# A change to a kernel

A Trainium2 kernel in raw Bass. Each change is traced through the code before it is run; then its result is given, and at the end why.

## The inputs

From the reference program:

~~~python
D_MODEL = 1024
BATCH = 1
SEQ = 512
DEPTH = 2
HEAD_DIM = 64
RET_HEADS = 4
FOX_HEADS = 4
RWKV_HEADS = 4
RET_W = RET_HEADS * HEAD_DIM
FOX_W = FOX_HEADS * HEAD_DIM
RWKV_W = RWKV_HEADS * HEAD_DIM
RET_CHUNK = 128
FOX_BLOCK = 128
ROPE_BASE = 10000.0
DECAY_LORA = 64
AAA_LORA = 64
GATE_LORA = 128
N_BRANCH = 3
D_FF = -(-(8 * D_MODEL) // (3 * 256)) * 256
NORM_EPS = 1e-6
RET_GN_EPS = 1e-5
RWKV_GN_EPS = 64e-5
RET_COLS = 4 * RET_W
FOX_COLS = 3 * FOX_W + FOX_HEADS
RWKV_COLS = 3 * RWKV_W + DECAY_LORA + AAA_LORA + GATE_LORA
GATE_COLS = N_BRANCH * D_MODEL
IN_COLS = RET_COLS + FOX_COLS + RWKV_COLS + GATE_COLS
DEPTH_2 = 1
ATTN_GROUPS = ((128, 1), (512, 4), (2048, 16))
N_ATTN_GROUPS = 3
HEADS_PER_GROUP = 8
HEAD_DIM_A = 64
ATTN_GROUP_WIDTH = HEADS_PER_GROUP * HEAD_DIM_A
ATTN_QKV_WIDTH = N_ATTN_GROUPS * ATTN_GROUP_WIDTH
DN_HEADS = 8
DN_HEAD_DIM = 128
DN_WIDTH = DN_HEADS * DN_HEAD_DIM
CONV_WIDTH = 4
CHUNK = 64
N_EXPERT_GROUPS = 4
TOP_K = 2
EPS = 1e-6
def setup_inputs(seed=0):
    out = dict(first_inputs(seed))
    for name, value in second_inputs(seed + 1).items():
        if name != "x":
            out[name + "_2"] = value
    return out
def setup_inputs(seed=0):
    import zlib
    import numpy as np
    out = dict(_drawn_inputs(seed))
    spreads = {}
    factors = {'ret_gn': 3.438,
     'fox_q_norm': 5.379,
     'fox_k_norm': 4.541,
     'rwkv_k_k': 31.509,
     'rwkv_k_a': 3.261,
     'rwkv_gn': 3.997,
     'q_norm_2': 8.0,
     'k_norm_2': 8.0,
     'dn_out_norm_2': 11.366,
     'b_router_group_2': 23.037,
     'b_router_expert_2': 40.654,
     'norm_ple_2': 39.681,
     'norm_ffn_2': 3.813}
    for name, (base, spread) in spreads.items():
        noise = np.random.default_rng([zlib.crc32(name.encode()), seed]).standard_normal(out[name].shape)
        drawn = base * np.exp(spread * noise) if base else spread * noise
        out[name] = __import__('jax').numpy.asarray(drawn.astype(out[name].dtype))
    for name, factor in factors.items():
        out[name] = (out[name] * factor).astype(out[name].dtype)
    return out
~~~

## The kernel

This version passes the check below. Parts that the changes do not touch are left out, as marked.

~~~python
import numpy as np
from contextlib import ExitStack, contextmanager
import concourse.bass as bass
from concourse import mybir
F32 = mybir.dt.float32
F32R = mybir.dt.float32r
ACT = mybir.ActivationFunctionType
ALU = mybir.AluOpType
AX = mybir.AxisListType
P = 128
S = 512
NT = S // P
D = 1024
DC = D // P
LAYERS = 2
HD = 64
# ... lines 17 to 24 left out
BASE = 16
# ... lines 26 to 96 left out
    at = dict(also) if also else {}
    n = 0
    for k in names:
        at[k] = sb[:, n:n + widths[k]]
        n += widths[k]
    for j, k in enumerate([*SCALARS, *LANES]):
        at[k] = at["scalars"][:, j:j + 1]
# ... lines 104 to 107 left out
    at, n = {}, 0
    for k, w in widths.items():
        at[k] = (n, n + w)
# ... lines 111 to 123 left out
        self.sem, self.total, self.base = sems(name), total, 0
# ... lines 125 to 129 left out
        self.base = self.total
    def up(self, n=1):
        self.total += n
        return self.sem, n
    def at(self, n):
        return self.sem, self.base + n
# ... lines 136 to 144 left out
        self.dve, self.act, self.after = dve, act, after
        self.rows, self.turns, self.free = rows, turns, free
# ... lines 147 to 151 left out
        self.first, self.used_up, self.free_at, self.before, self.due = None, 0, 0, None, None
# ... lines 153 to 159 left out
        self.pieces, self.blocks, self.units = [], [], []
        self.end = self.released = 0
        self.landed = [Mark(sems, f"flow_landed_{n}") for n in range(RAW_SLOTS)]
        self.heads, self.rests, self.products, self.emptied = (
            sems(f"flow_{n}") for n in ("heads", "rests", "products", "emptied"))
# ... lines 165 to 173 left out
    def block(self, dst, src, mark, used=(), first=None, slots=()):
# ... lines 175 to 183 left out
        u.start, u.end = self.end, self.end + u.ticks
        self.end = u.end
# ... lines 186 to 191 left out
        segments, before, on_bank, on_slot = 0, [], {}, {}
# ... lines 193 to 210 left out
        self.before = before
        split, last = [], -8
# ... lines 213 to 228 left out
    def act(self, t):
        self.run("act", t)
    def dve(self, t):
        self.run("dve", t)
    def loads(self):
        sp = self.nc.sync
        for dst, src, landed, used, first in self.blocks:
# ... lines 236 to 316 left out
        self.nc, self.sems, self.ps, self.flow, self.base_chunk = nc, sems, ps, flow, base_chunk
# ... lines 318 to 320 left out
        self.dve_chain, self.act_chain = Chain(nc.vector, Mark(sems, "dve_chain")), Chain(nc.scalar, Mark(sems, "act_chain"))
    def marks(self, *names):
        for n in names:
            if n not in self.signals:
                self.signals[n] = self.signals[GOES_ON[n]] if n in GOES_ON else Mark(self.sems, n)
            self.signals[n].begin()
        return [self.signals[n] for n in names]
    def at(self, name, chunk, shape, dt=F32):
        return self.nc.alloc_sbuf_tensor_at(name, [P, *shape], dt, offset=self.base_chunk + int(chunk * 2048))
# ... lines 330 to 332 left out
    nc, ps, flow, pe, v, a = k.nc, k.ps, k.flow, k.pe, k.v, k.a
    kept, squared, var, log, rstd, scaled, gated, halves = k.marks(
        "ln_kept", "ln_squared", "ln_var", "ln_log", "ln_rstd", "ln_scaled", "ln_gated", "ln_heads")
# ... lines 336 to 379 left out
    nc, ps, flow, pe, v, a, const = k.nc, k.ps, k.flow, k.pe, k.v, k.a, k.const
    turned, v_tok, weighted, th, y = k.turned, k.v_tok, k.turned, k.ret_th, k.y_ret
    values, kept, swapped, sines, step, gate = k.marks(
        "ret_values", "ret_kept", "ret_swapped", "ret_sines", "ret_turned", "ret_gate")
    scores, decayed, applied = k.marks("ret_scores", "ret_decayed", "ret_applied")
    units = [(2 * j + b, kt) for j in range(2) for kt in range(NT) for b in range(2)]
# ... lines 386 to 388 left out
    attn = k.unit_of[l, "ret"]
# ... lines 390 to 467 left out
def fox(k, l, proj, t0, ticks):
    H = 4
    nc, ps, flow, pe, v, a, const = k.nc, k.ps, k.flow, k.pe, k.v, k.a, k.const
    v_tok, z, e, lf, c_tok, rows, gain8 = k.v_tok, k.fox_z, k.fox_e, k.fox_lf, k.c_tok, k.fox_rows, k.gain8
# ... lines 472 to 474 left out
    forgets, scaled, by_token, values, v_kept, minus_abs, exped, logged, log_f, sums, copied = k.marks(
        "forget_rows", "forget_scaled", "forget_tokens", "fox_values", "fox_v_kept", "forget_abs", "forget_exp", "forget_log",
        "forget_log_f", "forget_sums", "forget_copied")
    mask_made, = k.marks("causal_mask_made")
    squared, qk_sums, qk_log, rstd, normed_qk = k.marks("fox_squared", "fox_qk_sums", "fox_qk_log", "fox_rstd", "fox_qk")
    rows_made, minus_made, logits, masked, topped, exps, totals, normed, turned, kept, applied, y_kept, halves = k.marks(
        "fox_rows", "fox_minus_c", "fox_logits", "fox_masked", "fox_top", "fox_exps", "fox_total", "fox_normed", "fox_turned",
        "fox_kept", "fox_applied", "fox_y_kept", "fox_heads")
    units = [(2 * j + b, i) for j in range(2) for i in range(NT) for b in range(2)]
# ... lines 484 to 693 left out
def rwkv_inputs(k, l, at):
    nc, ps, flow, pe, v, a, const = k.nc, k.ps, k.flow, k.pe, k.v, k.a, k.const
# ... lines 696 to 700 left out
    shift, mixed, halved, squashed, spread, made, gates, ready = k.marks(
# ... lines 702 to 704 left out
    turned, tokens, csums, copied, centred, exps, used, values, kept, ready2 = k.marks(
# ... lines 706 to 834 left out
    def tensor_part():
# ... lines 836 to 861 left out
        pe.wait_ge(*tokens.at(2))
# ... lines 863 to 868 left out
        pe.wait_ge(*used.at(2))
# ... lines 870 to 878 left out
    return ready2, kept
def rwkv_pairs(k, l, ready2, v_kept, at):
    nc, ps, flow, pe, v, a, const = k.nc, k.ps, k.flow, k.pe, k.v, k.a, k.const
# ... lines 882 to 888 stand in the diff
        pe.wait_ge(*v_kept.at(2))
        for g, (src, _, j) in enumerate(turns):
            if g >= 2:
                pe.wait_ge(*tokens.at(g - 1))
            for n in range(NT):
                last = nc.tensor.transpose(ps[4 + g % 2][:, n * P:(n + 1) * P], src[:, j * NT + n, :], const["ident"])
            last.then_inc(*turned.up())
            if g == 1:
                flow.pe(at(.1))
        for u0 in range(0, 16, 2):
            two = [(u, HD * (u % 2), units[u][1] // 2 * NT + units[u][0]) for u in (u0, u0 + 1)]
            n, h0 = units[u0]
            if u0 >= 4:
                pe.wait_ge(*masked.at(u0 - 2))
            for q, m in enumerate((bt, kt)):
                for u, b, jn in two:
                    last = nc.tensor.matmul(ps[u % 4][:, q * 256:(q + 1) * 256], m[b:b + HD, jn, :],
                                            ar[b:b + HD, jn, :, :], start=True, stop=True)
                    if q == 1:
                        last.then_inc(*pairs.up())
            flow.pe(at(.2 + .8 * (u0 + 2) / 16))
    def vector_part():
        flow.dve(at(.1))
        mask = const["before_upto"].unsqueeze(1).to_broadcast([P, 2, 256])
        for u in range(16):
            v.wait_ge(*pairs.at(u + 1))
            nc.vector.tensor_tensor(g_all[:, u, :].rearrange("p (a n) -> p a n", a=2),
                                    ps[u % 4][:, :].rearrange("p (a n) -> p a n", a=2), mask, ALU.mult).then_inc(*masked.up())
            flow.dve(at(.2 + .8 * (u + 1) / 16))
    def scalar_part():
        flow.act(at(0))
        for g, (_, dst, j) in enumerate(turns):
# ... lines 921 to 952 stand in the diff
        nc.vector.tensor_tensor(products, left, right, ALU.mult).then_inc(*steps.up())
        v.wait_ge(*steps.at(2 * j + 1))
        ins = nc.vector.tensor_tensor(to, to, products, ALU.add)
        if j < BASE - 2:
            ins.then_inc(*steps.up())
# ... lines 958 to 984 stand in the diff
        return at(.6 * x)
    def then(stage, s=0):
# ... lines 987 to 989 left out
    def some(s):
        return slice(s * HALF, (s + 1) * HALF)
# ... lines 992 to 994 left out
        return bank[r, u % HALF * 32:u % HALF * 32 + 32]
    def kept_bank(bank, r):
# ... lines 997 to 1002 stand in the diff
        g.wait_ge(*cleared.at(1))
        nc.gpsimd.memset(solved[:, 0:BASE * BASE:BASE + 1], 1.0).then_inc(*cleared.up())
        for m in whole[0:2]:
# ... lines 1006 to 1024 stand in the diff
                    last = nc.tensor.matmul(at_unit(bank, r, u), TT[r, u, :], halves(X[r, u:u + 1, :], 0), start=True, stop=True)
            last.then_inc(*update.up())
            for u in units(s):
                for r, bank in zip(sides, banks(3 + 2 * s)):
                    last = nc.tensor.matmul(at_unit(bank, r, u), X[r, u, :], halves(TT[r, u:u + 1, :], 1), start=True, stop=True)
            last.then_inc(*update_t.up())
        for s in range(SETS):
            flow.pe(then(2, s))
            pe.wait_ge(*inverse.at(s + 1))
            for u in units(s):
                for r, bank in zip(sides, banks(s)):
                    last = nc.tensor.matmul(at_unit(bank, r, u), upper[r, u, r], T[r, u, 0:32], start=True, stop=True)
            last.then_inc(*times.up())
        for s in range(SETS):
            flow.pe(then(3, s))
            pe.wait_ge(*kept.at(SETS + s + 1))
            pe.wait_ge(*inverse_t.at(s + 1))
# ... lines 1042 to 1044 left out
            last.then_inc(*update.up())
# ... lines 1046 to 1050 left out
        for s in range(SETS):
            flow.pe(then(4, s))
            pe.wait_ge(*inverse.at(SETS + s + 1))
            for u in units(s):
                c0 = u % HALF * H
                last = nc.tensor.matmul(ps[3 + s][high, c0:c0 + H], upper[low, u, high], T[low, u, :], start=True, stop=True)
            last.then_inc(*times.up())
        for s in range(SETS):
# ... lines 1059 to 1061 left out
            for u in units(s):
                c0 = u % HALF * H
# ... lines 1064 to 1066 left out
    def vector_part():
        for s in range(SETS):
            flow.dve(then(1, .5 + s))
            v.wait_ge(*update.at(s + 1))
            for r, bank in zip(sides, banks(2 + 2 * s)):
                left = halves(T[r, some(s), :], 0)
                ins = nc.vector.tensor_tensor(left, left, kept_bank(bank, r).rearrange("p u (two b) -> p u two b", two=2), ALU.add)
            ins.then_inc(*inverse.up())
            v.wait_ge(*update_t.at(s + 1))
            for r, bank in zip(sides, banks(3 + 2 * s)):
                right = halves(TT[r, some(s), :], 1)
                ins = nc.vector.tensor_tensor(right, right, kept_bank(bank, r).rearrange("p u (two b) -> p u two b", two=2), ALU.add)
            ins.then_inc(*inverse_t.up())
        for s in range(SETS):
            flow.dve(then(3, .5 + s))
            v.wait_ge(*update.at(SETS + s + 1))
            nc.vector.tensor_copy(T[32:64, some(s), 0:32], kept_bank(banks(2 + 2 * s)[0], slice(32, 64))).then_inc(*inverse.up())
            v.wait_ge(*update_t.at(SETS + s + 1))
            for r, bank in zip((slice(0, 32), slice(64, 96)), banks(3 + 2 * s)):
                ins = nc.vector.tensor_copy(TT[r, some(s), 32:64], kept_bank(bank, r))
            ins.then_inc(*inverse_t.up())
        flow.dve(then(5))
        v.wait_ge(*inverse_t.at(2 * SETS))
# ... lines 1090 to 1095 stand in the diff
            a.wait_ge(*times.at(s + 1))
            for r, bank in zip(sides, banks(s)):
                for b in range(2):
                    last = nc.scalar.activation(X[r, some(s), 32 * b:32 * b + 16], kept_bank(bank, r)[:, :, 16 * b:16 * b + 16],
                                                ACT.Copy, scale=const[f"rows_4_{b}"][r])
            last.then_inc(*kept.up())
        a.wait_ge(*cleared.at(6))
        for s in range(SETS):
            flow.act(then(2, .5 + s))
            a.wait_ge(*times.at(SETS + s + 1))
            for r, bank in zip(sides, banks(s)):
                last = nc.scalar.activation(Y[r, some(s), 0:32], kept_bank(bank, r), ACT.Copy, scale=const["rows_5"][r])
            last.then_inc(*kept.up())
        for s in range(SETS):
            flow.act(then(4, .5 + s))
            a.wait_ge(*times.at(2 * SETS + s + 1))
            nc.scalar.activation(X[sides[1], some(s), :], ps[3 + s][sides[1], :].rearrange("p (u n) -> p u n", n=H),
                                 ACT.Copy).then_inc(*kept.up())
        flow.act(then(5))
        a.wait_ge(*inverse_t.at(2 * SETS))
        nc.scalar.activation(upper[sides[0], :, 0:H], TT[sides[0], :, :], ACT.Copy).then_inc(*corner.up())
        for s in range(SETS):
            flow.act(then(5, .5 + s))
            a.wait_ge(*corners.at(s + 1))
# ... lines 1120 to 1127 stand in the diff
    return corner
def rwkv_scan(k, l, corner, at, norm):
    nc, ps, flow, pe, v, a, const = k.nc, k.ps, k.flow, k.pe, k.v, k.a, k.const
    ar, g_all, b_tok, k_tok, v_tok, z, u0, u1, fz, y = (k.ar, k.g_all, k.b_tok, k.k_tok, k.rw_v_tok, k.z, k.u0, k.u1, k.fz, k.y_rwkv)
    state, rhs, rhs_kept, solved, solved_kept, updates, outputs, added = k.marks(
# ... lines 1133 to 1136 left out
    def tensor_part():
        flow.pe(at(0))
        pe.wait_ge(*corner.at(4))
        for n in range(NT):
# ... lines 1141 to 1143 left out
            def update(b, j):
# ... lines 1145 to 1220 left out
FOX_UNIT, RWKV_UNIT, GATE_UNIT = 8, 14, 22
TABLES_1A = ["cos", "sin", "decay", "rot", "causal"]
TABLES_1B = ["head_mean", "head_sum", "upto", "before_upto", "centre"]
def first_memory(k, widths):
    at = k.at
# ... lines 1226 to 1240 left out
    k.sq, k.part = at("sq", 27, (2, S)), at("part", 29, (S,))
# ... lines 1242 to 1244 left out
    k.v_tok, k.turned, k.y_ret = at("v_tok", 55, (NT, 256)), at("turned", 57, (4, S)), at("y_ret", 61, (2, S))
# ... lines 1246 to 1253 left out
    k.b_tok, k.k_tok, k.rw_v_tok = (flat[:, m * 1024:(m + 1) * 1024].rearrange("p (n c) -> p n c", c=256) for m in range(3))
    k.bt, k.kt, k.ar = at("bt", 33, (8, P)), at("kt", 35, (8, P)), at("ar", 37, (8, 2, P))
    k.rw_gate, k.bonus, k.mx, k.rw_th = at("rw_gate", 41, (2, S)), at("bonus", 43, (2, S)), at("mx", 45, (8, S)), at("rw_th", 53, (2, S))
# ... lines 1257 to 1263 stand in the diff
    k.ff_head, k.ff_rest = at("ff_head", 33, (FC, S), F32R), at("ff_rest", 55, (FC, S), F32R)
def norm_steps(k, n, gain):
    nc, pe, v, a = k.nc, k.pe, k.v, k.a
    sq, part = (k.sq, k.part) if n < 5 else (k.sq_end, k.part_end)
# ... lines 1268 to 1273 left out
    def vector_part(c):
        if c == 1:
            v.wait_ge(*k.squares.at(8 * n + 2))
            nc.vector.tensor_tensor(part[:, :], sq[:, 0, :], sq[:, 1, :], ALU.add).then_inc(*k.parts.up())
        if c >= 2:
            v.wait_ge(*k.squares.at(8 * n + c + 1))
            v.wait_ge(*k.parts.at(7 * n + c - 1))
            nc.vector.tensor_tensor(part[:, :], part[:, :], sq[:, c % 2, :], ALU.add).then_inc(*k.parts.up())
# ... lines 1282 to 1297 left out
def mixer_units(k, l, dram):
    nc, flow, v, a = k.nc, k.flow, k.v, k.a
# ... lines 1300 to 1302 left out
    for c in range(22):
        p = flow.piece(dram["w_in"][l, c])
        def keep(v, m, c=c):
            if c == 0:
                v.wait_ge(*k.roots.at(n + 1))
            dst = k.proj[:, c, :] if c < RWKV_UNIT else k.shifted[:, c - RWKV_UNIT, 1:S + 1]
# ... lines 1309 to 1318 left out
    k.times[l] = [flow.units[k.units_of[l][c]].end for c in (FOX_UNIT - 1, RWKV_UNIT - 1, GATE_UNIT - 1)]
def branch_units(k, l, b, dram):
    nc, flow, v, a = k.nc, k.flow, k.v, k.a
    operand = normed(k, 2 * l)
    for i0 in range(0, DC, 2):
        pieces = [flow.piece(dram["w_in"][l, GATE_UNIT + b * DC + i]) for i in (i0, i0 + 1)]
        both = flow.piece(dram["paths"][l, b, i0 // 2])
# ... lines 1326 to 1335 left out
        for q in range(2):
# ... lines 1337 to 1340 left out
            def gated(v, m, q=q, i=i):
                v.wait_ge(*k.squashed.at((l * 3 + b) * DC + i + 1))
                dst = k.acc[:, i, :] if b == 0 else k.sgf[:, q, :]
# ... lines 1344 to 1358 left out
def residual_units(k, l, src, chunks, operand, n, gain, more=None, gained=None, prepare=None, then=None):
    nc, flow = k.nc, k.flow
# ... lines 1361 to 1379 left out
    nc, flow = k.nc, k.flow
# ... lines 1381 to 1407 left out
        gate, up = flow.piece(dram["w_gate_up"][l, 2 * f]), flow.piece(dram["w_gate_up"][l, 2 * f + 1])
# ... lines 1409 to 1416 left out
        for dst, src in ((k.w_beta, "w_beta"), (k.table_2a_sb, "tables_2a"), (k.table_2b_sb, "tables_2b")):
            a.dma_start(dst[:, :], dram[src]).then_inc(*k.table_2.up(16))
    last = l + 1 == LAYERS
# ... lines 1420 to 1423 left out
PART = 4
# ... lines 1425 to 1443 left out
def second_memory(k, widths):
    at = k.at
# ... lines 1446 to 1458 left out
    k.attn, k.ah, k.ar_rest = at("attn", 24, (4, S)), at("attn_head", 20, (4, S), F32R), at("attn_rest", 24, (4, S), F32R)
# ... lines 1460 to 1466 left out
    k.mix_wh, k.mix_wr, k.mix_pick = at("mix_wh", 32, (3, S), F32R), at("mix_wr", 35, (3, S), F32R), at("mix_pick", 38, (4 * P,), F32R)
    k.sgf2, k.pad = at("sgf_2", 73, (2, S)), at("pad", 75, (2, S + 3))
# ... lines 1469 to 1475 stand in the diff
    k.out_sq, k.out_rs = at("out_sq", 64, (2, S)), at("out_rs", 42, (2, S))
    k.zt = at("zt", 40, (2, S))
    k.acc_2, k.dh, k.dr = at("acc_2", 44, (DC, S)), at("dn_head", 52, (DC, S), F32R), at("dn_rest", 60, (DC, S), F32R)
# ... lines 1479 to 1481 left out
def blocks(x):
    return x.rearrange("p (b i) -> p b i", b=4)
def window_units(k, g, dram):
    nc, flow = k.nc, k.flow
# ... lines 1486 to 1503 left out
def conv_units(k, hf, dram):
    nc, flow, v, a = k.nc, k.flow, k.v, k.a
    operand = normed(k, 4)
    out = []
    for q in range(3):
        for c in range(PART):
# ... lines 1510 to 1512 left out
            dst, tap, b = k.x[hf][q][:, c, :], k.param_2("conv")[:, 4 * chunk:4 * chunk + 4], n % 2
# ... lines 1514 to 1518 left out
            def taps(v, m, b=b, dst=dst, tap=tap, seen=seen):
                v.wait_ge(*k.tapped.at(seen + 1))
                for j in (2, 1, 0):
                    ins = nc.vector.scalar_tensor_tensor(dst, k.pad[:, b, j:j + S], tap[:, j:j + 1], dst, ALU.mult, ALU.add)
# ... lines 1523 to 1535 left out
def path_units(k, b, dram):
    nc, flow = k.nc, k.flow
    operand = normed(k, 4)
    depth, head, rest, split = ((4, k.ah, k.ar_rest, k.attn_split), (8, k.dh, k.dr, k.dn_split))[b]
    for i0 in range(0, DC, 2):
        pieces = [flow.piece(dram["w_in_2"][Z_UNIT + DC + b * DC + i]) for i in (i0, i0 + 1)]
        both = [flow.piece(dram[("path_a", "path_b")[b]][i]) for i in ((i0 // 2,), (i0, i0 + 1))[b]]
# ... lines 1543 to 1550 left out
        for q in range(2):
# ... lines 1552 to 1554 left out
            def gated(v, m, q=q, i=i):
                v.wait_ge(*k.squashed_2.at(b * DC + i + 1))
                dst = k.acc_2[:, i, :] if b == 0 else k.sgf2[:, q, :]
# ... lines 1558 to 1572 left out
    nc, flow, v, a = k.nc, k.flow, k.v, k.a
# ... lines 1574 to 1597 left out
def unit_norm(k, chunks, sums, scale, done, at, after=None, beside=None):
    nc, ps, flow, pe, v, a = k.nc, k.ps, k.flow, k.pe, k.v, k.a
# ... lines 1600 to 1641 left out
    def vector_part():
        for j in range(n):
            flow.dve(at((j + .5) / n))
            v.wait_ge(*rstd.at(j + 1))
            src, gain, dst, _ = chunks[j]
# ... lines 1647 to 1654 left out
def window_group(k, g, at_norm, at, beside=None, weights=None):
    nc, ps, flow, pe, v, a, const = k.nc, k.ps, k.flow, k.pe, k.v, k.a, k.const_2
# ... lines 1657 to 1660 left out
    logits, masked, topped, exps, v_turned, v_kept, turned, kept, applied = k.marks(
# ... lines 1662 to 1866 left out
        self.shifted, self.exps, self.weights, self.turned, self.heads, self.rests = k.marks(
            "mix_shifted", "mix_exps", "mix_weights", "mix_turned", "mix_kept", "mix_rests")
# ... lines 1869 to 1888 left out
def window_mix(k, mixing, gates, at):
    nc, ps, flow, pe, v, a, const = k.nc, k.ps, k.flow, k.pe, k.v, k.a, k.const_2
    w, w_head, w_rest, pick, acc, term = k.mix_w, k.mix_wh, k.mix_wr, k.mix_pick, k.mix_acc, k.mix_term
    picked, rows, used, mixed, heads = k.marks("mix_pick", "mix_rows", "mix_used", "mix_done", "mix_heads")
    weights, turned, w_heads, w_rests = mixing.weights, mixing.turned, mixing.heads, mixing.rests
# ... lines 1894 to 1915 left out
    def vector_part():
# ... lines 1917 to 1921 left out
        for c in range(4):
            for g in range(3):
                v.wait_ge(*rows.at(c * 3 + g + 1))
                dst = acc[:, :] if g == 0 else term[:, g - 1, :]
# ... lines 1926 to 1951 left out
class DeltaGates:
    def __init__(self, k):
        self.k = k
        self.turned, self.copied, self.back = k.marks("st_turned", "st_copied", "st_back")
# ... lines 1956 to 2045 left out
    def spread_part(self):
        k, nc, v = self.k, self.k.nc, self.k.v
        v.wait_ge(*self.squashed.at(1))
        k.dve_chain(nc.vector.tensor_scalar(k.beta[:, :, :], k.beta[:, :, :], 0.5, 0.5, ALU.mult, ALU.add))
        k.dve_chain(nc.vector.tensor_scalar(k.mbeta[:, :, :], k.beta[:, :, :], -1.0, None, ALU.mult))
        nc.vector.tensor_scalar(k.hbeta[:, :, :], k.beta[:, :, :], 0.5, None, ALU.mult)
        v.wait_ge(*self.exps.at(1))
        nc.vector.tensor_tensor(k.mbeg[:, :, :], k.mbeta[:, :, :], k.eg[:, :, :], ALU.mult).then_inc(*k.gates_ready.up())
def delta_pairs(k, hf, at):
# ... lines 2055 to 2063 stand in the diff
        return t[:, :, :].rearrange("p (n h) t -> p n h t", h=PART)[:, :, h, :]
    def wide(t, h):
        return t[:, :, hf * PART + h:hf * PART + h + 1].to_broadcast([P, NT, P])
    def tensor_part():
        for h in range(PART):
            flow.pe(at(h / PART))
# ... lines 2070 to 2072 left out
            else:
                pe.wait_ge(*centred.at(4 * h))
                pe.wait_ge(*row_exps.at(h))
# ... lines 2076 to 2078 left out
            last.then_inc(*rows.up())
            if h:
                pe.wait_ge(*scaled.at(h))
# ... lines 2082 to 2084 left out
            last.then_inc(*betas.up())
# ... lines 2086 to 2110 left out
    def vector_part():
        v.wait_ge(*k.dn_normed.at(hf * 8 + 8))
        v.wait_ge(*k.gates_ready.at(2))
        for h in range(PART):
            flow.dve(at((h + .1) / PART))
            v.wait_ge(*betas.at(h + 1))
            if h >= 2:
                v.wait_ge(*keys.at(h - 1))
            nc.vector.tensor_tensor(kb[:, h % 2, :], kk[:, h, :], ps[1][:, :], ALU.mult).then_inc(*scaled.up())
            v.wait_ge(*row_exps.at(h + 1))
            for n in range(NT):
                nc.vector.scalar_tensor_tensor(tile(dl[:, h % 2, :], n), tile(ps[0], n), k.g_cum[:, n, hf * PART + h:hf * PART + h + 1],
                                               const["causal_t"], ALU.subtract, ALU.add).then_inc(*centred.up())
            flow.dve(at((h + .4) / PART))
            v.wait_ge(*queries.at(h + 1))
            nc.vector.tensor_tensor(q[:, h, :], q[:, h, :], er[:, h % 2, :], ALU.mult).then_inc(*used.up())
            v.wait_ge(*tokens.at(2 * h + 1))
            nc.vector.tensor_tensor(mine(k.k_tail, h), ps[4][:, :].rearrange("p (n t) -> p n t", n=NT), wide(k.tail, h),
                                    ALU.mult).then_inc(*kept.up())
            v.wait_ge(*tokens.at(2 * h + 2))
            nc.vector.tensor_tensor(vv[:, h, :].rearrange("p (n t) -> p n t", n=NT), ps[5][:, :].rearrange("p (n t) -> p n t", n=NT),
                                    wide(k.hbeta, h), ALU.mult).then_inc(*kept.up())
            flow.dve(at((h + .7) / PART))
            v.wait_ge(*decays.at(h + 1))
            nc.vector.tensor_tensor(mine(k.ai_t, h), ps[2][:, :].rearrange("p (n t) -> p n t", n=NT),
                                    dl[:, h % 2, :].rearrange("p (n t) -> p n t", n=NT), ALU.mult).then_inc(*attn.up())
            v.wait_ge(*keys.at(h + 1))
# ... lines 2138 to 2143 stand in the diff
            a.wait_ge(*rows.at(h + 1))
# ... lines 2145 to 2157 stand in the diff
    state, r0, vn = k.state, k.r0, k.vn
    ready, read, used, rhs, solved, kept, outputs, updates, out_kept = k.marks(
        "ds_state", "ds_read", "ds_used", "ds_rhs", "ds_solved", "ds_kept", "ds_outputs", "ds_updates", "ds_out_kept")
    def half(bank):
        return bank[:, :].rearrange("p (h t) -> p h t", h=PART)
    def at_head(bank, h):
        return bank[:, h * P:(h + 1) * P]
    def tensor_part():
        flow.pe(at(0))
        pe.wait_ge(*corner.at(4))
        for n in range(NT):
            to = slice(n * P, (n + 1) * P)
            flow.pe(at(n / NT))
            pe.wait_ge(*ready.at(n + 1))
# ... lines 2172 to 2236 left out
def mixer_2(k, dram):
    nc, flow, v = k.nc, k.flow, k.v
    ends = [flow.units[u[-1]].end + 2 for u in k.win_unit] + [flow.units[u[-1]].end + 2 for u in k.conv_unit]
    ends.append(flow.units[k.path_a_end].end + 2)
    def to(t):
        for run in (flow.pe, flow.dve, flow.act):
            run(t)
    def part(t0, t1, f0, f1):
        return lambda done: t0 + (t1 - t0) * (f0 + (f1 - f0) * done)
# ... lines 2246 to 2257 left out
    window_group(k, 1, part(ends[1], ends[2], 0, .25), part(ends[1], ends[2], .25, 1), beside=gates)
    gates.last_scalar_part()
    mixing = Mixing(k)
    window_group(k, 2, part(ends[2], ends[3], 0, .12), part(ends[2], ends[3], .12, .7), weights=mixing)
    window_mix(k, mixing, gates, part(ends[2], ends[3], .7, 1))
    for hf in range(2):
        t0, t1 = ends[3 + hf] + 9, ends[4 + hf] + (9 if hf == 0 else 0)
        to(t0)
        q, kk, _ = k.x[hf]
        k.norm_sq, k.norm_rs = k.dn_sq, k.dn_rs
# ... lines 2268 to 2275 stand in the diff
                  k.const_2["ones"], 1.0 / P, k.out_normed, part(t0, t1, .92, 1))
EXPERTS, TILES, RING = 4, 7, 9
LATE = {
# ... lines 2279 to 2281 left out
    "moe_slots": "pr_masked", "moe_exps": "rw_exps", "moe_gap_exp": "rw_kept", "tile_heads": "inv_placed",
    "tile_rests": "inv_inverse_t", "glu_squashed": "pr_tokens", "glu_done": "inv_inverse", "glu_heads": "inv_kept",
    "glu_rests": "inv_times", "y_kept": "inv_update", "p_heads": "sc_rhs_kept", "p_rests": "sc_added",
    "ple_squashed": "inv_corner", "ple_done": "sc_state"}
GOES_ON.update(LATE)
def third_memory(k, sems):
    at, flow = k.at, k.flow
# ... lines 2289 to 2297 left out
    k.tokens = [at(f"tokens_{n}", c, (NT, P)) for n, c in enumerate((46, 47))]
# ... lines 2299 to 2313 left out
    k.top, k.t1, k.t2, k.pg, k.w1, k.w2 = (small(n, (NT, 1)) for n in ("top", "t1", "t2", "pg", "w1", "w2"))
# ... lines 2315 to 2341 left out
def token_units(k, c, dram):
    nc, flow, b = k.nc, k.flow, 2 + c % 2
    def turn(pe, m):
# ... lines 2345 to 2350 left out
        rows = k.ps[0][0:20, :]
# ... lines 2352 to 2367 left out
    def rows(v, m):
# ... lines 2369 to 2371 left out
def route_units(k):
    nc, flow = k.nc, k.flow
    link, table = k.dve_chain, k.route_table
    up_to_128, tiles, group, to_three, token, three = (
# ... lines 2376 to 2378 left out
    def wide(t, n=4):
# ... lines 2380 to 2386 left out
    def done(m):
# ... lines 2388 to 2398 left out
    flow.unit(None, [], None, [], [(.3, token_root)], turns=token_sums, free=[], ticks=1)
# ... lines 2400 to 2419 left out
    flow.unit(None, [], None, [(.1, group_of)], turns=logits_turn, free=[], ticks=1)
# ... lines 2421 to 2454 left out
    flow.unit(None, [], None, [(.1, ranks)], turns=counts_turn, free=[], ticks=2)
# ... lines 2456 to 2463 left out
    def first_weights(v, m):
        nc.vector.tensor_tensor(k.e[:, :, :], k.lg[:, :, 0:4], wide(k.top), ALU.subtract).then_inc(*k.late["moe_shifted"].up())
        for g in range(4):
            ins = nc.vector.tensor_tensor(k.sel[:, :, 4 * g:4 * g + 4], k.lg[:, :, 4 + 4 * g:8 + 4 * g],
# ... lines 2468 to 2480 left out
    def last_weights(v, m):
# ... lines 2482 to 2494 left out
        for t in range(NT):
            ins = nc.vector.tensor_tensor(k.scales_is[:, t, :].rearrange("p (j n) -> p j n", n=5),
# ... lines 2497 to 2510 left out
    nc, flow = k.nc, k.flow
# ... lines 2512 to 2521 left out
    nc, flow, n = k.nc, k.flow, 2 * j + half
    bank = 6 if n == 1 else 7
    c0, c1 = 4 * half, 4 * half + 4
# ... lines 2525 to 2535 left out
    turned = k.ps[bank][:, :].rearrange("p (c n) -> p c n", n=P)
# ... lines 2537 to 2544 left out
    flow = k.flow
# ... lines 2546 to 2556 left out
    used = k.ring_pieces[n - RING] if n >= RING else []
# ... lines 2558 to 2600 left out
def expert_down(k, i, dram):
# ... lines 2602 to 2622 left out
    k.down_unit[i] = flow.unit(None, [(pieces[t // 2], t % 2 * S) for t in range(4)], operand, [(1, p_rests)] if embeds else [],
                               [(.6, keep)] if e == EXPERTS - 1 else [(.6, p_heads)] if embeds else [],
                               rows=lambda t: (2 * (j % 2) + t % 2, e == 0 and t < 2, e == EXPERTS - 1 and t >= 2),
# ... lines 2626 to 2779 left out
def stream(nc, sems, ps, dram, xT, act, widths, base, base_chunk, pk_2):
# ... lines 2781 to 2834 left out
    for dst, src in ((k.table_b_sb[:, :], dram["tables_1b"]), (k.lora[:, :, :], dram["lora_1"]), (pk_2, dram["params_2"])):
        nc.scalar.dma_start(dst, src).then_inc(*k.loaded.up(16))
# ... lines 2837 to 2843 left out
    for to, eng in ((flow.pe, k.pe), (flow.dve, k.v), (flow.act, k.a)):
        to(k.times[0][0] + 2)
        eng.wait_ge(*k.loaded.at(48))
    for l in range(LAYERS):
        ret_ready, fox_ready, rwkv_ready = (t + 2 for t in k.times[l])
        end = flow.units[paths_end[l][1]].end
        retention(k, l, k.proj, ret_ready, fox_ready - ret_ready)
        fox(k, l, k.proj, fox_ready, rwkv_ready - fox_ready)
        whole = pace(rwkv_ready, end - rwkv_ready)
# ... lines 2853 to 2865 stand in the diff
    for to in (flow.pe, flow.dve, flow.act):
        to(INF)
# ... lines 2868 to 2870 left out
def program(nc, dram, widths):
    with ExitStack() as ctx:
# ... lines 2873 to 2876 left out
        base = constant_views(base_table, TABLES_0, widths)
        base["all"] = base_table[:, :]
        with ExitStack() as signals:
# ... lines 2880 to 2883 left out
            stream(nc, sems, ps, dram, xT, (head, rest), widths, base, -(-nc.sbuf_base // 64) * 64, pk_2[:, :])
# ... lines 2885 to 2953 left out
~~~

## The check

Each version is built for the chip and then run in the instruction-level simulator with its race detector on. The run must end, and the outputs must be finite and agree with the reference within bounds. A version can fail by a data race, a semaphore race, a deadlock, NaN or inf, wrong values, a read of memory that it has not written, or a refusal by the build. The simulator fills memory that was never written with NaN and refuses most reads of bytes that still belong to an earlier tile.

## Change 1, to the kernel above

~~~diff
--- before.py
+++ after.py
@@ -882,7 +882,7 @@
     bt, kt, ar, g_all = k.bt, k.kt, k.ar, k.g_all
     units = [(n, h) for n in range(NT) for h in range(4)]
     turns = [(bt, k.b_tok, 0), (bt, k.b_tok, 1), (kt, k.k_tok, 0), (kt, k.k_tok, 1)]
-    turned, tokens, pairs, masked = k.marks("pr_turned", "pr_tokens", "pr_pairs", "pr_masked")
+    turned, tokens, pairs, masked, blocks_packed = k.marks("pr_turned", "pr_tokens", "pr_pairs", "pr_masked", "inv_packed")
     def tensor_part():
         flow.pe(at(0))
         pe.wait_ge(*ready2.at(3))
@@ -921,32 +921,39 @@
             a.wait_ge(*turned.at(g + 1))
             nc.scalar.activation(dst[:, :, j * P:(j + 1) * P], ps[4 + g % 2][:, :].rearrange("p (t n) -> p t n", t=NT),
                                  ACT.Copy).then_inc(*tokens.up())
+        for i in range(2):
+            flow.act(at(.3 + .5 * (i + 1)))
+            a.wait_ge(*masked.at(8 * (i + 1)))
+            pack_blocks(k, g_all[:, 8 * i:8 * i + 8, 0:P], packed(k.inverse_1)[:, 8 * i:8 * i + 8, :], blocks_packed)
         flow.act(at(1))
     tensor_part()
     vector_part()
     scalar_part()
-    return masked
-def lane_blocks(k, upper, lanes, blocks, ready, cleared, done, at):
+    return blocks_packed
+def packed(memory):
+    return memory[2][:, :, :].rearrange("p u n -> p (u n)")[:, 0:512].rearrange("p (u n) -> p u n", n=32)
+def pack_blocks(k, upper, to, signal):
+    for a in range(4):
+        rows = slice(32 * a, 32 * a + 32)
+        last = k.nc.scalar.activation(to[rows], upper[rows, :, rows], ACT.Copy)
+    last.then_inc(*signal.up())
+def lane_blocks(k, narrow, lanes, wide, ready, cleared, done, at):
     nc, flow, v = k.nc, k.flow, k.v
     given, solved, term, both, apart_rows = lanes
-    t, tt, placed = blocks
+    turned, = k.marks("inv_turned")
     steps, = k.marks("base_steps")
     own = k.const["lanes_0"], k.const["lanes_1"]
     g, x = (m.rearrange("p (i j) -> p i j", j=BASE) for m in (given, solved))
-    def group(m, a):
-        return m[32 * a:32 * a + 32]
     flow.dve(at(0))
     v.wait_ge(*ready)
-    for a in range(4):
-        ins = nc.vector.transpose(group(both, a).rearrange("p (s c r) -> p c s r", s=2, r=BASE),
-                                  group(upper, a)[:, :, 32 * a:32 * a + 32].rearrange("p u (s c) -> p c s u", s=2))
-    k.dve_chain(ins)
+    k.dve_chain(nc.vector.transpose(both.rearrange("p (s c r) -> p c s r", s=2, r=BASE),
+                                    narrow.rearrange("p u (s c) -> p c s u", s=2)))
     k.dve_chain(nc.vector.tensor_scalar(term, both[:, 256:512], own[1], None, ALU.mult))
     k.dve_chain(nc.vector.scalar_tensor_tensor(given, both[:, 0:256], own[0], term, ALU.mult, ALU.add))
     v.wait_ge(*cleared.at(2))
     for j in range(BASE - 1):
         if j % 3 == 0:
-            flow.dve(at(.2 + .5 * j / (BASE - 1)))
+            flow.dve(at(.1 + .7 * j / (BASE - 1)))
         m, n = BASE - 1 - j, j + 1
         products = term[:, 0:m * n].rearrange("p (i k) -> p i k", k=n)
         left, right, to = g[:, n:BASE, j:j + 1].to_broadcast([P, m, n]), x[:, j:j + 1, 0:n].to_broadcast([P, m, n]), x[:, n:BASE, 0:n]
@@ -958,27 +965,23 @@
             v.wait_ge(*steps.at(2 * j + 2))
         else:
             ins.then_inc(*done.up())
-    flow.dve(at(.75))
+    flow.dve(at(.85))
     v.wait_ge(*done.at(1))
     for s in range(2):
         ins = nc.vector.tensor_scalar(apart_rows[:, s * 256:(s + 1) * 256], solved, own[s], None, ALU.mult)
     k.dve_chain(ins)
-    v.wait_ge(*cleared.at(4))
-    for m, order, to_order in ((t, "p (s i k) -> p k s i", "p u (s k) -> p k s u"), (tt, "p (s i k) -> p i s k", "p u (s i) -> p i s u")):
-        flow.dve(at(.85 if m is t else .95))
-        for a in range(4):
-            c0 = 32 * (a % 2)
-            nc.vector.transpose(group(m, a)[:, :, c0:c0 + 32].rearrange(to_order, s=2),
-                                group(apart_rows, a).rearrange(order, s=2, k=BASE)).then_inc(*placed.up())
+    for m, order, to_order in ((wide[0], "p (s i k) -> p k s i", "p u (s k) -> p k s u"), (wide[1], "p (s i k) -> p i s k", "p u (s i) -> p i s u")):
+        nc.vector.transpose(m.rearrange(to_order, s=2), apart_rows.rearrange(order, s=2, k=BASE)).then_inc(*turned.up())
+    return turned
 def triangular_inverse(k, upper, memory, ready, at):
     nc, ps, flow, pe, v, a, g, const = k.nc, k.ps, k.flow, k.pe, k.v, k.a, k.nc.gpsimd, k.const
-    T, TT, X, Y = memory
+    T, TT, X, Y, narrow = memory
     H, SETS, HALF = P // 2, 2, 8
     whole = [m[:, :, :].rearrange("p u n -> p (u n)") for m in (T, TT, X, Y)]
-    given, term, both = (whole[2][:, c0:c1] for c0, c1 in ((0, 256), (256, 512), (512, 1024)))
-    solved, apart_rows = whole[3][:, 0:256], whole[3][:, 256:768]
-    cleared, done, placed, times, kept, update, update_t, inverse, inverse_t, corners, corner = k.marks(
-        "base_cleared", "base_done", "inv_placed", "inv_times", "inv_kept", "inv_update", "inv_update_t", "inv_inverse",
+    term, apart_rows, solved, given = whole[2][:, 0:256], whole[3][:, 0:512], whole[3][:, 512:768], whole[3][:, 768:1024]
+    t_narrow, tt_narrow = narrow[:, :, :], whole[3][:, 512:1024].rearrange("p (u n) -> p u n", n=32)
+    cleared, done, placed, placed_t, times, kept, update, update_t, inverse, inverse_t, corners, corner = k.marks(
+        "base_cleared", "base_done", "inv_placed", "inv_placed_t", "inv_times", "inv_kept", "inv_update", "inv_update_t", "inv_inverse",
         "inv_inverse_t", "inv_corners", "inv_corner")
     sides = [slice(0, H), slice(H, P)]
     def base(x):
@@ -997,6 +1000,11 @@
         return bank[r, 0:256].rearrange("p (u n) -> p u n", n=32)
     def halves(m, right):
         return m.rearrange("p u (two b) -> p u two b", two=2)[:, :, :, 16 * right:16 * right + 16]
+    def spread(copy, src, dst, s):
+        for q in range(4):
+            rows, c0 = slice(32 * q, 32 * q + 32), 32 * (q % 2)
+            last = copy(dst[rows, some(s), c0:c0 + 32], src[rows, some(s), :])
+        return last
     def pool_part():
         g.wait_ge(*ready)
         nc.gpsimd.memset(solved, 0.0).then_inc(*cleared.up())
@@ -1006,19 +1014,22 @@
             nc.gpsimd.memset(m, 0.0).then_inc(*cleared.up())
         g.wait_ge(*done.at(1))
         nc.gpsimd.memset(whole[2], 0.0).then_inc(*cleared.up())
-        g.wait_ge(*placed.at(8))
+        g.wait_ge(*turned.at(2))
+        for s in range(SETS):
+            spread(nc.gpsimd.tensor_copy, tt_narrow, TT, s).then_inc(*placed_t.up())
+        g.wait_ge(*placed_t.at(SETS))
         nc.gpsimd.memset(whole[3], 0.0).then_inc(*cleared.up())
     def tensor_part():
         flow.pe(then(0))
         for s in range(SETS):
-            pe.wait_ge(*placed.at(4))
+            pe.wait_ge(*placed.at(s + 1))
             for u in units(s):
                 for r, bank in zip(sides, banks(s)):
                     last = nc.tensor.matmul(at_unit(bank, r, u), upper[r, u, r], halves(T[r, u:u + 1, :], 0), start=True, stop=True)
             last.then_inc(*times.up())
         flow.pe(then(1))
         for s in range(SETS):
-            pe.wait_ge(*placed.at(8))
+            pe.wait_ge(*placed_t.at(s + 1))
             pe.wait_ge(*kept.at(s + 1))
             for u in units(s):
                 for r, bank in zip(sides, banks(2 + 2 * s)):
@@ -1090,6 +1101,11 @@
         nc.vector.tensor_copy(upper[sides[1], :, H:P], TT[sides[1], :, :]).then_inc(*corner.up())
         flow.dve(at(1))
     def scalar_part():
+        flow.act(base(1))
+        a.wait_ge(*turned.at(1))
+        a.wait_ge(*cleared.at(4))
+        for s in range(SETS):
+            spread(lambda to, src: nc.scalar.activation(to, src, ACT.Copy), t_narrow, T, s).then_inc(*placed.up())
         flow.act(then(0, .5))
         a.wait_ge(*cleared.at(5))
         for s in range(SETS):
@@ -1120,8 +1136,9 @@
             nc.scalar.activation(upper[sides[0], some(s), H:P], ps[s][sides[0], :].rearrange("p (u n) -> p u n", n=H),
                                  ACT.Copy).then_inc(*corner.up())
         flow.act(at(1))
+    turned = lane_blocks(k, packed(memory), (given, solved, term, apart_rows, apart_rows), (t_narrow, tt_narrow), ready, cleared, done,
+                         base)
     pool_part()
-    lane_blocks(k, upper, (given, solved, term, both, apart_rows), (T, TT, placed), ready, cleared, done, base)
     tensor_part()
     vector_part()
     scalar_part()
@@ -1257,7 +1274,8 @@
     k.lw, k.ag, k.kk, k.k2 = at("lw", 55, (2, S)), at("ag", 57, (2, S)), at("kk", 59, (2, S)), at("k2", 61, (2, S))
     k.cm, k.cum, k.lw_tok = at("cm", 47, (2, S)), at("cum", 51, (2, S)), at("lw_tok", 51, (8, P))
     k.g_all = at("g_all", 45, (16, 512))
-    k.inverse_1 = [at("inv_t_1", 33, (16, HD)), at("inv_tt_1", 35, (16, HD)), at("inv_x_1", 65, (16, HD)), at("inv_y_1", 61, (16, HD))]
+    k.inverse_1 = [at("inv_t_1", 33, (16, HD)), at("inv_tt_1", 35, (16, HD)), at("inv_x_1", 61, (16, HD)), at("inv_y_1", 77, (16, HD)),
+                   at("inv_narrow_1", 21.5, (16, 32))]
     k.z, k.u0, k.u1 = at("z", 65, (2, HD)), at("u0", 65.25, (256,)), at("u1", 65.75, (256,))
     k.y_rwkv, k.rw_sq, k.rw_rs = at("y_rwkv", 61, (2, S)), at("rw_sq", 45, (2, S)), at("rw_rs", 47, (2, S))
     k.mh, k.mr = at("mh", 33, (DC, S), F32R), at("mr", 41, (DC, S), F32R)
@@ -1469,7 +1487,8 @@
     k.x = [[at(f"dn_{h}_{q}", c, (PART, S)) for q, c in enumerate(p)] for h, p in enumerate(((69, 44, 48), (28, 32, 36)))]
     k.dn_rows = at("dn_rows", 26, (S,))
     k.low_t, k.ai_t, k.k_tail = at("low_t", 52, (4 * PART, P)), at("ai_t", 56, (4 * PART, P)), at("k_tail", 60, (4 * PART, P))
-    k.inverse_2 = [at(f"inv_{n}_2", c, (16, HD)) for n, c in (("t", 40), ("tt", 64), ("x", 42), ("y", 66))]
+    k.inverse_2 = [at(f"inv_{n}_2", c, (16, w)) for n, c, w in (("t", 40, HD), ("tt", 64, HD), ("x", 42, HD), ("y", 66, HD),
+                                                                ("narrow", 77.25, 32))]
     k.dl, k.er, k.kb = at("dl", 64, (2, S)), at("er", 66, (2, S)), at("kb", 40, (2, S))
     k.dn_sq, k.dn_rs = at("dn_sq", 64, (2, S)), at("dn_rs", 40, (4, S))
     k.state, k.r0, k.vn = at("state", 40, (PART, P)), at("r0", 41, (PART, P)), at("vn", 42, (PART, P))
@@ -2055,9 +2074,9 @@
     nc, ps, flow, pe, v, a, const = k.nc, k.ps, k.flow, k.pe, k.v, k.a, k.const_2
     q, kk, vv = k.x[hf]
     dl, er, kb = k.dl, k.er, k.kb
-    rows, betas, keys, queries, tokens, scaled, centred, decays, row_exps, lowered, attn, used, kept = k.marks(
+    rows, betas, keys, queries, tokens, scaled, centred, decays, row_exps, lowered, attn, used, kept, blocks_packed = k.marks(
         "dp_rows", "dp_betas", "dp_keys", "dp_queries", "dp_tokens", "dp_scaled", "dp_centred", "dp_decays", "dp_row_exps",
-        "dp_lower", "dp_attn", "dp_used", "dp_kept")
+        "dp_lower", "dp_attn", "dp_used", "dp_kept", "inv_packed")
     def tile(m, n):
         return m[:, n * P:(n + 1) * P]
     def mine(t, h):
@@ -2138,6 +2157,13 @@
             nc.vector.tensor_tensor(mine(k.low_t, h), ps[3][:, :].rearrange("p (n t) -> p n t", n=NT),
                                     dl[:, h % 2, :].rearrange("p (n t) -> p n t", n=NT), ALU.mult).then_inc(*lowered.up())
         flow.dve(at(1))
+    def pack(i):
+        a.wait_ge(*lowered.at(2 * i + 2))
+        two = [m.rearrange("p (n h) t -> p n h t", h=PART)[:, :, 2 * i:2 * i + 2, :] for m in (k.low_t[:, :, :], packed(k.inverse_2))]
+        for q in range(4):
+            r = slice(32 * q, 32 * q + 32)
+            last = nc.scalar.activation(two[1][r], two[0][r, :, :, r], ACT.Copy)
+        last.then_inc(*blocks_packed.up())
     def scalar_part():
         for h in range(PART):
             flow.act(at((h + .2) / PART))
@@ -2145,13 +2171,16 @@
             if h >= 2:
                 a.wait_ge(*used.at(h - 1))
             nc.scalar.activation(er[:, h % 2, :], ps[0][:, :], ACT.Exp).then_inc(*row_exps.up())
+            if h == PART - 1:
+                pack(0)
             a.wait_ge(*centred.at(4 * h + 4))
             nc.scalar.activation(dl[:, h % 2, :], dl[:, h % 2, :], ACT.Exp).then_inc(*decays.up())
         flow.act(at(1))
+        pack(1)
     tensor_part()
     vector_part()
     scalar_part()
-    return lowered
+    return blocks_packed
 def delta_scan(k, hf, corner, at):
     nc, ps, flow, pe, v, a, const = k.nc, k.ps, k.flow, k.pe, k.v, k.a, k.const_2
     q, kk, vv = k.x[hf]
@@ -2268,8 +2297,8 @@
         unit_norm(k, [(x[:, c, :], gain, x[:, c, :], k.conv_done.at(hf * 12 + n * PART + c + 1))
                       for n, (x, gain) in enumerate(((q, k.const_2["dn_half_scale"]), (kk, k.const_2["half"]))) for c in range(PART)],
                   k.const_2["ones"], 0.25, k.dn_normed, part(t0, t1, 0, .12), k.out_normed.at(PART) if hf else None)
-        lowered = delta_pairs(k, hf, part(t0, t1, .12, .35))
-        corner = triangular_inverse(k, k.low_t[:, :, :], k.inverse_2, lowered.at(PART), part(t0, t1, .35, .75))
+        blocks = delta_pairs(k, hf, part(t0, t1, .12, .35))
+        corner = triangular_inverse(k, k.low_t[:, :, :], k.inverse_2, blocks.at(2), part(t0, t1, .35, .75))
         out_kept = delta_scan(k, hf, corner, part(t0, t1, .75, .92))
         k.norm_sq, k.norm_rs = k.out_sq, k.out_rs
         unit_norm(k, [(q[:, c, :], k.param_2("dn_out_norm"), q[:, c, :], out_kept.at(NT)) for c in range(PART)],
@@ -2853,13 +2882,10 @@
         def part(f0, f1):
             return lambda done: whole(f0 + (f1 - f0) * done)
         ready, kept = rwkv_inputs(k, l, part(0, .36))
-        first_paths = flow.units[paths_end[l][0]]
-        for to in (flow.pe, flow.dve, flow.act):
-            to(first_paths.end + 3)
-        k.a.wait_ge(flow.products, first_paths.done)
-        masked = rwkv_pairs(k, l, ready, kept, part(.5, .58))
-        corner = triangular_inverse(k, k.g_all[:, :, 0:P], k.inverse_1, masked.at(16), part(.58, .8))
-        rwkv_scan(k, l, corner, part(.8, .93), part(.93, 1))
+        done = rwkv_pairs(k, l, ready, kept, part(.36, .46))
+        corner = triangular_inverse(k, k.g_all[:, :, 0:P], k.inverse_1, done.at(2), part(.46, .76))
+        k.v.wait_ge(flow.products, flow.units[paths_end[l][0]].done)
+        rwkv_scan(k, l, corner, part(.76, .91), part(.91, 1))
     mixer_2(k, dram)
     names = [n for n in GOES_ON if n in LATE]
     k.late = dict(zip(names, k.marks(*names)))
~~~

### Trace

1. Hunks in order.
- `rwkv_pairs`: new mark `inv_packed`. ACT packs diagonal 32x32 blocks of `g_all` into `packed(k.inverse_1)`, and the function returns that mark.
- - `lane_blocks`: the per-group loops become whole 128-partition transposes, `v.wait_ge(*cleared.at(4))` goes, and `inv_turned` is new.
- `triangular_inverse`: five memories, a new layout in X and Y, and `inv_placed_t`. Pool spreads `tt_narrow` into TT, and ACT spreads `t_narrow` into T.
- `first_memory`: X moves 65→61, Y moves 61→77, narrow is at 21.5.
- `second_memory`: narrow is at 77.25.
- `delta_pairs`: `pack(0)` and `pack(1)`; callers wait for `blocks.at(2)`.
- Layer loop: the ACT wait on `first_paths` goes, and a DVE wait stands before `rwkv_scan`.

2. Packing shapes. `packed(memory)` is X viewed as 1024 columns, of which the first 512 are read as 16 units of 32. For a=0, rows 0:32 and columns 0:32; for a=3, rows 96:128 and columns 96:128. Trip i=0 waits `masked.at(8)` and takes units 0..7; trip i=1 waits `masked.at(16)` and takes 8..15. Two increments meet `done.at(2)`. Input and output partitions agree, and ACT may read and write SBUF. Legal.

3. Are the packed bytes free? X is 4096 bytes, chunks 61 to 63, shared with `k2` and `y_ret`. DVE reaches `masked` 8 only after its own input work, and PE starts pairs after `ready2.at(3)`. No printed reader of `k2` follows. In the second half X is 42 to 44. `dn_rs` (40 to 44) feeds the norm ending at `dn_normed`, and DVE waits for `dn_normed` 8 before any `lowered`. `kb` is 40 to 42 and does not touch X.

4. Whole transposes. Input "p u (s c) -> p c s u" gives 16 x 2 x 16, and the output view is 16 x 2 x 16, hence 512 columns each. The Trainium skill's VectorE page says the transpose works on independently transposed 32x32 blocks, so four partition groups in one instruction equal the four old ones.

5. Aliases inside X and Y. `both` and `apart_rows` are Y[0:512], `solved` is Y[512:768], `given` is Y[768:1024], `term` is X[0:256]. The first transpose reads X[0:512] and is chained before `term` overwrites it. `apart_rows` overwrites `both` only after `done.at(1)`. The second result `tt_narrow` covers `solved` and `given`, whose last reader, the `apart_rows` pair, is chained ahead. Each holds.

6. Counts of `cleared`: solved 1, diagonal 2, T 3, TT 4, X 5, Y 6. ACT waits 4 before T, 5 before X, 6 before Y. X is cleared after `done.at(1)`, behind the last use of `term`. Y is cleared after `placed_t.at(2)`, so `tt_narrow` has been read. PE waits `placed.at(s + 1)` and `placed_t.at(s + 1)` for s=0,1, matching one increment per set.

7. Writers of TT before the spread. Pool runs `nc.gpsimd.memset(m, 0.0).then_inc(*cleared.up())` over TT as increment 4. Then come `done.at(1)`, the X memset, `turned.at(2)`, and `spread(nc.gpsimd.tensor_copy, tt_narrow, TT, s)`. Does anything order the copy after the memset of the same bytes? `done` and `turned` come from DVE, whose only wait on this mark is now `cleared.at(2)`. The removed `cleared.at(4)` was the DVE wait guarding both T and TT. Its replacement on ACT guards T and feeds `placed`, which Pool does not wait for. Pool itself has no `cleared.at(4)`.

8. Does Pool program order close this? The Trainium skill's GPSIMD page says consecutive Pool instructions are no barrier between the Q7 cores, though core k serves its own 16 partitions in order. Here both writes are partition-aligned, so the chip itself would probably give the right bytes. A checker of semaphore order has less to go on. The same function writes `g.wait_ge(*cleared.at(1))` between two overlapping Pool memsets, and `g.wait_ge(*placed_t.at(SETS))` before Pool overwrites what Pool read. By that usage an own-engine overlap needs a semaphore, and this one lacks it. The suspicion stays open.

9. ACT's flow position: `at(.3 + .5 * (i + 1))` gives .8 and 1.3. With part(.36, .46) the second is .49, while DVE has run its flow to .46 and then waits for `ready`, which ACT gives after .49. Could ACT's flow work need DVE flow work in that gap? That is .03 of a span holding two branches of gates and paths, roughly one unit. The rules for bank rotation are left out, so a cycle is possible but not shown.

10. The moved wait. `k.v.wait_ge(flow.products, ...)` stands at about .76, where DVE flow has already passed both the old start .5 and the first of two path branches, so PE should not need that DVE. It guards `z`, `u0` and `u1` at 65, which the inverse no longer touches. The places of `flat`, the ret heads, and the users of 21.5 and 77 to 79 are left out.

11. `delta_pairs`: `pack(0)` at h=3 waits `lowered` 2, whose `decays` 1 and 2 ACT has already issued. `pack(1)` waits `lowered` 4 after `decays` 4. No cycle. Y (66) is `er` and TT (64) is `dl`; their last DVE reads precede `lowered` 4. Narrow at 77.25 lies above `pad`, which ends at 75 + 4120/2048 = 77.01.

12. Three new semaphores are taken; the total is left out. Weighing: the arithmetic and alias checks hold. One printed access pair with no ordering semaphore is Pool's TT memset against Pool's TT copy, which a detector that does not count Pool program order would report on the first inverse. The .03 lead of ACT is a smaller risk of deadlock. The forecast leans to a data race, with a pass quite possible if same-core Pool order is accepted.

Verdict before the run: it fails with a data race (chance of passing: 46 in 100).

### Result

The version deadlocked.

~~~text
DeadlockException: Deadlock detected!
simulate(): machine quiescent with 37 timeline(s) still parked — deadlock:
  core 0 I-24097: parked on SemWait { wait: SyncWait { sync_type: semaphore, id: 105, ant_name: Some("flow_rests"), wait_mode: sem_ge_imm, wait_value: Some(35), wait_reg: None }, receive_overhead_ns: 0 }
  core 0 I-2505: parked on SemWait { wait: SyncWait { sync_type: semaphore, id: 107, ant_name: Some("flow_emptied"), wait_mode: sem_ge_imm, wait_value: Some(36), wait_reg: None }, receive_overhead_ns: 8 }
  core 0 I-2512: parked on SemWait { wait: SyncWait { sync_type: semaphore, id: 234, ant_name: Some("inv_packed"), wait_mode: sem_ge_imm, wait_value: Some(2), wait_reg: None }, receive_overhead_ns: 7 }
  core 0 I-2605: parked on SemWait { wait: SyncWait { sync_type: semaphore, id: 234, ant_name: Some("inv_packed"), wait_mode: sem_ge_imm, wait_value: Some(2), wait_reg: None }, receive_overhead_ns: 35 }
[cut]
~~~

## Trying a fix

Step 9 found it: ACT's second pack sits at 1.3, so `inv_packed` never reaches 2, while `flow_emptied` 36 and `flow_rests` 35 also stay parked. The message is cut. Packs belong at .6 and 1.0. Steps 7 and 8 left a Pool overlap, also mended.

~~~diff
--- before.py
+++ after.py
@@ -923,5 +923,5 @@
                                  ACT.Copy).then_inc(*tokens.up())
         for i in range(2):
-            flow.act(at(.3 + .5 * (i + 1)))
+            flow.act(at(.2 + .4 * (i + 1)))
             a.wait_ge(*masked.at(8 * (i + 1)))
             pack_blocks(k, g_all[:, 8 * i:8 * i + 8, 0:P], packed(k.inverse_1)[:, 8 * i:8 * i + 8, :], blocks_packed)
@@ -1016,4 +1016,5 @@
         nc.gpsimd.memset(whole[2], 0.0).then_inc(*cleared.up())
         g.wait_ge(*turned.at(2))
+        g.wait_ge(*cleared.at(5))
         for s in range(SETS):
             spread(nc.gpsimd.tensor_copy, tt_narrow, TT, s).then_inc(*placed_t.up())
~~~

ACT now packs at .6 and 1.0, where DVE issues `masked` 8 and 16, so neither engine's flow passes the other before `ready`. The wait for `cleared` 5 uses increments Pool has already issued, hence adds no cycle, and orders the TT copy after its memset. The left-out users of chunks 21.5 and 77 to 79, and the moved DVE wait, could still show a race. A pass is more likely than not. Chance of passing: 70 in 100.

The patched version passed the check.

The run confirms that the two edits together clear the deadlock; it tests neither alone. An added wait cannot clear a deadlock, so the new pack targets did; the Pool wait is not proven necessary, and the patched version was not run on a chip. The messages name no engine and the flow's own code is left out, so which item of the stream closed the circle is inferred. The new pack time cures the cycle and keeps the packing. The wait for `cleared` 5 orders the TT copy after the TT memset.

## Why change 1 failed

The rule: before an engine gives a result, it must not be sent through work of the shared stream that needs the engine waiting for that result, where that engine reaches its share of the work only after its wait. Here ACT was sent to .49 before the second pack, while DVE stopped at .46 to wait for it. Before the change ACT did nothing for `ready` after `at(1)`. A chip would hang too: the Trainium skill's page on hangs names unsatisfiable semaphore waits. For Pool, overlapping writes that different cores may serve need a wait or an explicit drain between them; DVE's removed `cleared.at(4)`, ahead of the old transposes, ordered their writes to T and TT after Pool's memsets.

The trace in hindsight. Step 9 had the place and the numbers, yet called the cycle possible but not shown. Step 12 then ranked it as "a smaller risk of deadlock" behind a data race, so the verdict named the wrong failure. The printed order `flow.act(...)`, then the pack, against DVE's `v.wait_ge(*ready)` showed a circular wait as soon as one item that depends on DVE fell in the gap.

Step 8 was also wrong about the chip. Pool's cores are counted from the operand's start partition, so a copy that starts at row 32 is served by other cores than those that cleared the same rows in the TT memset, which starts at 0. Same-core order does not protect those bytes, and the hazard is real. Step 6's counts are not touched by this: each Pool copy spans 32 rows, so by the same counting the same cores serve all of them in order, and the increment on the last copy of a set covers the others.

No run shows the Pool race of step 7 alone: the deadlock ended the first run, and the patched version already had the wait.

To carry over. When work is placed in a shared stream by time, evaluate every target at the last loop trip, and compare it with the point where the engine waiting for that result stops; a target past 1 deserves to be followed to the cycle.
